# A change to a kernel

A Trainium2 kernel in raw Bass. Each change is traced through the code before it is run; then its result is given, and at the end why.

## The inputs

From the reference program:

~~~python
D_MODEL = 1024
BATCH = 1
SEQ = 256
DEPTH = 2
CONV_WIDTH = D_MODEL // 2
CONV_GROUPS = 8
CONV_KERNEL = 31
N_HEADS = 8
HEAD_DIM = 64
N_KV_HEADS = 2
GQA = N_HEADS // N_KV_HEADS
ATTN_WIDTH = N_HEADS * HEAD_DIM
KV_WIDTH = N_KV_HEADS * HEAD_DIM
MIX_WIDTH = CONV_WIDTH + ATTN_WIDTH
N_BRANCH = 3
IN_WIDTH = 2 * CONV_WIDTH + ATTN_WIDTH + 6 * KV_WIDTH + N_HEADS * N_BRANCH
CMP_BLOCK = 32
CMP_STRIDE = 16
CMP_HIDDEN = 256
SEL_BLOCK = 64
SEL_TOPK = 8
WINDOW = 512
Q_BLOCK = 128
FORCE_BONUS = 1e4
NEG_INF = -1e30
D_FF = 2816
N_EXPERTS = 8
TOP_K = 2
D_FF_EXPERT = 3584
N_DENSE = (DEPTH + 1) // 2
N_MOE = DEPTH // 2
EPS = 1e-6
kernel_name = "hymba_conformer_nsa_moe_block"
_drawn_inputs = setup_inputs
def setup_inputs(seed: int = 0) -> dict:
    key = jax.random.key(seed)
    ks = jax.random.split(key, 32)
    def nrm(k, shape, scale):
        return jax.random.normal(k, shape, jnp.float32) * scale
    L, Dh = DEPTH, HEAD_DIM
    return {
        "x": nrm(ks[0], (BATCH, SEQ, D_MODEL), 1.0),
        "attn_norm_g": 1.0 + nrm(ks[1], (L, D_MODEL), 0.02),
        "w_in": nrm(ks[2], (L, D_MODEL, IN_WIDTH), D_MODEL ** -0.5),
        "conv_dw_w": nrm(ks[3], (L, CONV_KERNEL, CONV_WIDTH), CONV_KERNEL ** -0.5),
        "conv_dw_b": nrm(ks[4], (L, CONV_WIDTH), 0.02),
        "conv_ln_g": 1.0 + nrm(ks[5], (L, CONV_WIDTH), 0.02),
        "conv_ln_b": nrm(ks[6], (L, CONV_WIDTH), 0.02),
        "q_norm_g": 1.0 + nrm(ks[7], (L, Dh), 0.02),
        "k_norm_g": 1.0 + nrm(ks[8], (L, N_BRANCH, Dh), 0.02),
        "cmp_pos_k": nrm(ks[9], (L, CMP_BLOCK, Dh), 0.1),
        "cmp_pos_v": nrm(ks[10], (L, CMP_BLOCK, Dh), 0.1),
        "cmp_k_w1": nrm(ks[11], (L, CMP_BLOCK * Dh, CMP_HIDDEN), (CMP_BLOCK * Dh) ** -0.5),
        "cmp_k_b1": nrm(ks[12], (L, CMP_HIDDEN), 0.02),
        "cmp_k_w2": nrm(ks[13], (L, CMP_HIDDEN, Dh), CMP_HIDDEN ** -0.5),
        "cmp_k_b2": nrm(ks[14], (L, Dh), 0.02),
        "cmp_v_w1": nrm(ks[15], (L, CMP_BLOCK * Dh, CMP_HIDDEN), (CMP_BLOCK * Dh) ** -0.5),
        "cmp_v_b1": nrm(ks[16], (L, CMP_HIDDEN), 0.02),
        "cmp_v_w2": nrm(ks[17], (L, CMP_HIDDEN, Dh), CMP_HIDDEN ** -0.5),
        "cmp_v_b2": nrm(ks[18], (L, Dh), 0.02),
        "w_out": nrm(ks[19], (L, MIX_WIDTH, D_MODEL), MIX_WIDTH ** -0.5),
        "ffn_norm_g": 1.0 + nrm(ks[20], (L, D_MODEL), 0.02),
        "dense_w1": nrm(ks[21], (N_DENSE, D_MODEL, D_FF), D_MODEL ** -0.5),
        "dense_w3": nrm(ks[22], (N_DENSE, D_MODEL, D_FF), D_MODEL ** -0.5),
        "dense_w2": nrm(ks[23], (N_DENSE, D_FF, D_MODEL), D_FF ** -0.5),
        "router_w": nrm(ks[24], (N_MOE, D_MODEL, N_EXPERTS), D_MODEL ** -0.5),
        "moe_w1": nrm(ks[25], (N_MOE, N_EXPERTS, D_MODEL, D_FF_EXPERT), D_MODEL ** -0.5),
        "moe_w3": nrm(ks[26], (N_MOE, N_EXPERTS, D_MODEL, D_FF_EXPERT), D_MODEL ** -0.5),
        "moe_w2": nrm(ks[27], (N_MOE, N_EXPERTS, D_FF_EXPERT, D_MODEL), D_FF_EXPERT ** -0.5),
    }
def setup_inputs(seed=0):
    import zlib
    import numpy as np
    out = dict(_drawn_inputs(seed))
    spreads = {}
    factors = {'q_norm_g': 2.689,
     'k_norm_g': 4.149,
     'cmp_pos_k': 3.113,
     'cmp_k_b1': 8.0,
     'cmp_k_b2': 6.557,
     'cmp_v_b1': 2.822,
     'cmp_v_b2': 3.737}
    for name, (base, spread) in spreads.items():
        noise = np.random.default_rng([zlib.crc32(name.encode()), seed]).standard_normal(out[name].shape)
        drawn = base * np.exp(spread * noise) if base else spread * noise
        out[name] = __import__('jax').numpy.asarray(drawn.astype(out[name].dtype))
    for name, factor in factors.items():
        out[name] = (out[name] * factor).astype(out[name].dtype)
    return out
~~~

## The kernel

This version passes the check below. Parts that the changes do not touch are left out, as marked.

~~~python
from contextlib import ExitStack
import concourse.bass as bass
from concourse import mybir
P = 128
BANK = 512
ALU = mybir.AluOpType
ACT = mybir.ActivationFunctionType
F32 = mybir.dt.float32
F32R = mybir.dt.float32r
I32 = mybir.dt.int32
AX_X = mybir.AxisListType.X
NEG = -1e30
EPS = 1e-6
def hymba_trunk(nc, x, w_in, cmp_k_w1, cmp_v_w1, w_out, dense_w1, dense_w3, dense_w2,
                moe_w1, moe_w3, moe_w2, small, rows, router, out):
    S, D = x.shape
    L = w_in.shape[0]
    CONV = w_out.shape[1] // 2
    HD, KV, G = 64, 2, 4
    H = KV * G
    TAPS = 31
    CMP_BLOCK, CMP_STRIDE = 32, 16
    NCMP = (S - CMP_BLOCK) // CMP_STRIDE + 1
    CPAD = 32
    MC = CPAD + NCMP
# ... lines 26 to 32 left out
    LP = CMP_BLOCK * HD // P
# ... lines 34 to 39 left out
    FCH = FE // BANK
    FB = BANK // P
# ... lines 42 to 45 left out
    col, at = {}, 0
    for name, n in sizes:
        col[name] = at
        at += n
    NSM = at
    assert small.shape[2] == NSM
    SLOTS, SLOT, PIECE, RAW, SPLIT = 4, 8 * BANK, 4 * BANK, 7, 3
    DG = 2 * P
    NDG = FD // DG
# ... lines 55 to 80 left out
    with ctx:
        def sb(name, shape, dt=F32):
            return ctx.enter_context(nc.sbuf_tensor(name, shape, dt))
        def sem(name):
            return ctx.enter_context(nc.semaphore(name))
# ... lines 86 to 95 left out
        par = sb("par", [P, L, NSM])
# ... lines 97 to 99 left out
        before = sb("before", [P, P])
# ... lines 101 to 131 left out
        mixT = attention_phase.enter_context(nc.sbuf_tensor("mixT", [P, KD, S], F32))
# ... lines 133 to 135 left out
        kcT = attention_phase.enter_context(nc.sbuf_tensor("kcT", [P, KV * CPAD], F32))
# ... lines 137 to 143 left out
        z_, qT_, kT_, pt_, u_, y_, sq_, sig_ = carve(
            [NT * ZA, G * S, 2 * S, 2 * 4 * BANK, CC * (PAD + S), CC * S, 2 * BANK, 2 * S])
# ... lines 146 to 163 left out
        probs_early = [spare(0, KV * BANK, 4112) for _ in range(2)]
        spare(2, 2 * LP * 2 * CPAD, 10256)
        blkT = pt_[:, 0:2 * LP * 2 * CPAD].rearrange("p (a l m) -> p a l m", a=2, l=LP)
        probsT_early = spare(2, KV * 2 * BANK, 10256).rearrange("p (b k n) -> p k b n", b=2, k=KV)
        probs_late = [spare(1 + 2 * (n // 2), KV * BANK, (0, 6160, 0, 12304)[1 + 2 * (n // 2)]) for n in range(4)]
        def chunk_part(at):
            return w_split[:, at:at + 2 * KD * P].rearrange("p (a k n) -> p a k n", a=2, k=KD)
        glu_hi = {1: chunk_part(2064), 2: chunk_part(4112)}
        glu_lo = {1: chunk_part(0), 2: chunk_part(6160)}
        z_hi = [w_split[:, at:at + 4 * BANK].rearrange("p (k n) -> p k n", k=4) for at in (2064, 4112)]
        z_lo = [w_split[:, at:at + 4 * BANK].rearrange("p (k n) -> p k n", k=4) for at in (0, 6160)]
        aT_hi, aT_lo = [w_split[:, at:at + KD * S].rearrange("p (k t) -> p k t", k=KD) for at in (8208, 10256)]
        hn_flat = hn[:].rearrange("p i d -> p (i d)")
        zdup = hn_flat[:, 0:NT * 4 * P].rearrange("p (i a e d) -> p i a e d", i=NT, a=4, e=2)
        qn = hn_flat[:, 0:NT * AW].rearrange("p (i g k d) -> p i g k d", i=NT, g=G, k=KV)
        kn = hn_flat[:, NT * AW:NT * AW + NT * 2 * P].rearrange("p (i b k d) -> p i b k d", i=NT, b=2, k=KV)
        probs = [a.rearrange("p (k n) -> p k n", k=KV) for a in probs_early + probs_late]
        free_hn = NT * AW + NT * 2 * P
        negmax, psumr, pscale = [
            hn_flat[:, free_hn + a * 48:free_hn + (a + 1) * 48].rearrange("p (u k g) -> p u k g", k=KV, g=G)
# ... lines 184 to 188 left out
        hT_hi, hT_lo = sb_d("hT_hi", [P, KD, S], F32R), sb_d("hT_lo", [P, KD, S], F32R)
        glu_hi[3], glu_lo[3] = [a[:].rearrange("p k t -> p (k t)").rearrange("p (h k n) -> p h k n", h=2, k=KD)
                                for a in (hT_hi, hT_lo)]
        dact_hi, dact_lo = sb_d("dact_hi", [P, 2, 2, S], F32R), sb_d("dact_lo", [P, 2, 2, S], F32R)
        dsg, dact = sb_d("dsg", [P, 2, 2 * S]), sb_d("dact", [P, 2, 2 * S])
# ... lines 194 to 202 left out
        selT = sb_e("selT", [P, S], F32R)
# ... lines 204 to 207 left out
        bank = [ctx.enter_context(nc.psum_tensor(f"bank{b}", [P, BANK], F32)) for b in range(8)]
        x_loaded, par_loaded = [sem(f"x{i}_loaded") for i in range(NT)], sem("par_loaded")
        glu_arrived = [sem(f"glu{h}_arrived") for h in range(2)]
        slot_arrived = [sem(f"slot{s}_arrived") for s in range(SLOTS)]
        piece_arrived = [sem(f"piece{s}_arrived") for s in range(RAW)]
        const_step, const_ready = sem("const_step"), sem("const_ready")
        pads_ready, mask_ready = sem("pads_ready"), sem("mask_ready")
        ss_ready, ms_ready, rms_ready, hn_ready = sem("ss_ready"), sem("ms_ready"), sem("rms_ready"), sem("hn_ready")
        hT_psum, hT_ready = sem("hT_psum"), sem("hT_ready")
        z_hi_ready, z_lo_ready = sem("z_hi_ready"), sem("z_lo_ready")
        aT_hi_ready, aT_lo_ready, glu_hi_ready, glu_lo_ready = (
            sem("aT_hi_ready"), sem("aT_lo_ready"), sem("glu_hi_ready"), sem("glu_lo_ready"))
        glu_psum, sig_ready, u_ready, conv_step = sem("glu_psum"), sem("sig_ready"), sem("u_ready"), sem("conv_step")
        conv_done = sem("conv_done")
        z_psum, z_ready = sem("z_psum"), sem("z_ready")
        blk_clear = sem("blk_clear")
        zdup_ready, zdup_psum, blk_ready = sem("zdup_ready"), sem("zdup_psum"), sem("blk_ready")
        hid_psum, hid_ready, hidT_psum, hidT_ready = sem("hid_psum"), sem("hid_ready"), sem("hidT_psum"), sem("hidT_ready")
        cmp_psum, vc_ready, kcn_ready, kcT_psum, kcT_ready = (
            sem("cmp_psum"), sem("vc_ready"), sem("kcn_ready"), sem("kcT_psum"), sem("kcT_ready"))
        stat_ready, rstat_ready, cstat_ready, rcstat_ready = (
            sem("stat_ready"), sem("rstat_ready"), sem("cstat_ready"), sem("rcstat_ready"))
# ... lines 230 to 264 left out
        def source(kind, l, c):
            if kind == "win":
                n = min(BANK, w_in.shape[2] - c * BANK)
                return w_in[l, :, c * BANK:c * BANK + n].rearrange("(k p) n -> p k n", p=P), KD, n
            if kind == "cmp":
                w = (cmp_k_w1, cmp_v_w1)[c]
                return w[l].rearrange("(k p) n -> p k n", p=P), LP, HID
# ... lines 272 to 277 left out
        def view(kind, l, c):
            _, k, n = source(kind, l, c)
            return slot(slot_of[kind, l, c])[:, 0:k * n].rearrange("p (k n) -> p k n", k=k)
# ... lines 281 to 285 left out
        def last_read(key):
# ... lines 287 to 289 left out
            return {"win": (glu_psum, CC * (l + 1)) if c < 2 else (z_psum, 6 * l + Z_COUNT[c - 2][1]),
# ... lines 291 to 305 left out
        def exp_count(l, n, kv=KV - 1):
            done = sum(KV * un[3] for un in units[:n])
            return l * sum(KV * un[3] for un in units) + done + (kv + 1) * units[n][3]
        def kv_count(l, n, kv=KV - 1):
            return KV * (NU * l + n) + kv + 1
        GLU_BANK = (0, 6, 7, 5)
        Z_COUNT, Z_BANK = ((5, 6), (1, 2), (3, 4)), ((0, 5), (2, 1), (4, 3))
        MEAN_BANK, VAR_BANK, DEV_BANK = (0, 1), (4, 6), (3, 1)
        ZDUP_BANK, HID_BANK, KC_BANK, CS_BANK = (6, 7), 2, 6, 7
# ... lines 315 to 317 left out
        PT_BANK = ((0, 7), (4, 5), (4, 6), (5, 6), (5, 6), (0, 7))
# ... lines 319 to 330 left out
        def _(sp):
# ... lines 332 to 334 left out
            for key in stream:
                if key in slot_of:
                    n = slot_of[key]
                    parts, dst, arrived = (2 * (n % SLOTS), 2 * (n % SLOTS) + 1), slot(n), slot_arrived[n % SLOTS]
                else:
                    t = piece_of[key]
                    parts, dst, arrived = (place(t),), raw(t), piece_arrived[t % RAW]
# ... lines 342 to 344 left out
                src, k, m = source(*key)
                dst = dst[:, 0:k * m].rearrange("p (k n) -> p k n", k=k)
                if key in halved:
                    sp.dma_start(dst[:, :, 0:S], src[:, :, 0:S]).then_inc(glu_arrived[0], 16)
                    if key[2] == 1:
                        for c in range(2):
                            sp.dma_start(view("win", key[1], c)[:, :, S:BANK],
                                         source("win", key[1], c)[0][:, :, S:BANK]).then_inc(glu_arrived[1], 16)
                else:
                    sp.dma_start(dst, src).then_inc(arrived, 16)
            def stream_expert(j, e, first):
# ... lines 356 to 358 left out
                for m, (kind, c, half) in enumerate(expert_stream):
# ... lines 360 to 365 left out
                    if kind == "e2":
                        src = w2[:, c * FB + 2 * half:c * FB + 2 * half + 2, :]
                        dst = raw(t).rearrange("p (k n) -> p k n", k=2)
                    else:
                        src = (w1 if kind == "e1" else w3)[:, 4 * half:4 * half + 4, c * BANK:(c + 1) * BANK]
                        dst = raw(t).rearrange("p (k n) -> p k n", k=4)
                    sp.dma_start(dst, src).then_inc(piece_arrived[t % RAW], 16)
# ... lines 373 to 387 left out
        def _(pl):
# ... lines 389 to 393 left out
            nc.gpsimd.memset(group_mean[:], 1.0 / HD).then_inc(const_step, 1)
# ... lines 395 to 400 left out
            pl.wait_ge(const_step, 10)
# ... lines 402 to 405 left out
            for m, fill in ((cmask, 0.0), (cneg, NEG)):
                nc.gpsimd.affine_select(out=m[:], in_=m[:], compare_op=ALU.is_ge, fill=fill,
                                        base=-(CMP_BLOCK - 1), pattern=[[P, NT], [-CMP_STRIDE, NCMP]],
# ... lines 409 to 411 left out
            for n, p0 in enumerate((0, HD)):
                pl.wait_ge(const_ready, 5 + n)
                blk = group_mean[p0:p0 + HD, HD - p0:2 * HD - p0]
                nc.gpsimd.memset(blk, 0.0).then_inc(const_ready, 1)
            pl.wait_ge(const_ready, 7)
# ... lines 417 to 419 left out
            for l in range(L):
                def norm(m):
                    for i in range(NT):
                        pl.wait_ge(ms_ready, NT * m + i + 1)
                        nc.gpsimd.tensor_tensor(rms[:, i:i + 1], ss[:, i:i + 1], minus_half[:, 0:1],
                                                ALU.pow).then_inc(rms_ready, 1)
                def squares(h):
                    pl.wait_ge(centred_ready, 2 * l + h + 1)
                    part = slice(2 * h, 2 * h + 2)
                    nc.gpsimd.tensor_tensor(u[:, part, PAD:], y[:, part, :], y[:, part, :],
                                            ALU.mult).then_inc(squares_ready, 1)
                def deviations(h):
                    pl.wait_ge(var_ready, 2 * l + h + 1)
                    c = slice(LN0 + 8 * h, LN0 + 8 * h + 8)
                    nc.gpsimd.tensor_tensor(rstat[:, c], stat[:, c], minus_half[:, 0:8], ALU.pow).then_inc(rvar_ready, 1)
                def qk_deviations(i):
                    pl.wait_ge(stat_ready, NT * l + i + 1)
                    nc.gpsimd.tensor_tensor(rstat[:, 12 * i:12 * i + 12], stat[:, 12 * i:12 * i + 12],
                                            minus_half[:, 0:12], ALU.pow).then_inc(rstat_ready, 1)
                def compressed_deviations():
                    pl.wait_ge(cstat_ready, l + 1)
                    nc.gpsimd.tensor_tensor(cstat[0:MC, 1:2], cstat[0:MC, 0:1], minus_half[0:MC, 0:1],
                                            ALU.pow).then_inc(rcstat_ready, 1)
                def weighted(n, kv):
                    i, b, h0, nh = units[n]
                    keys = (i + 1) * P
                    pl.wait_ge(scale_ready, kv_count(l, n, kv))
                    p3 = probs[n][:, kv, :].rearrange("p (h k) -> p h k", h=nh)
                    nc.gpsimd.tensor_tensor(p3, p3, pscale[:, n, kv, 0:nh].unsqueeze(2).to_broadcast([P, nh, keys]),
                                            ALU.mult).then_inc(p_ready, 1)
                if l > 0:
# ... lines 451 to 456 stand in the diff
                weighted(0, 0)
                squares(0)
                weighted(0, 1)
                weighted(1, 0)
                weighted(1, 1)
                deviations(0)
                weighted(2, 0)
                weighted(2, 1)
# ... lines 465 to 474 left out
        def _(sc):
            sc.dma_start(par[:], small.rearrange("l p n -> p l n")).then_inc(par_loaded, 16)
            sc.dma_start(rows_sb[0:33:32, :], rows[:, :]).then_inc(par_loaded, 16)
            sc.dma_start(router_sb[:], router.rearrange("(k p) e -> p k e", p=P)).then_inc(par_loaded, 16)
            def p_(l, name, i=0, n=1):
                return par[:, l, col[name] + i:col[name] + i + n]
            def square_sum(m, i, n):
# ... lines 482 to 485 left out
                part = slice(n * BANK, (n + 1) * BANK)
# ... lines 487 to 500 left out
            for l in range(L):
                square_sums(2 * l)
                if l == 0:
                    sc.wait_ge(par_loaded, 48)
                    for n in range(L):
                        nc.scalar.mul(q_gain[:, n:n + 1], p_(n, "q_g"), HD ** -0.5).then_inc(act_step, 1)
# ... lines 507 to 511 left out
                def z_high(c, part):
# ... lines 513 to 516 left out
                    wait_slot(sc, "win", l, 2 + c)
                    nc.scalar.copy(z_hi[part], view("win", l, 2 + c)[:, 4 * part:4 * part + 4, :]).then_inc(z_hi_ready, 1)
                def gate_of_glu(c):
# ... lines 520 to 522 left out
                    nc.scalar.activation(sig[:, c % 2, :], bank[GLU_BANK[c]][:, S:2 * S],
                                         ACT.Sigmoid).then_inc(sig_ready, 1)
                def doubled(i):
                    sc.wait_ge(z_ready, 6 * l + Z_COUNT[1][i])
                    src = z[:, i, KC0:KC0 + 4 * HD].rearrange("p (a d) -> p a d", a=4)
                    nc.scalar.copy(zdup[:, i], src.unsqueeze(2).to_broadcast([P, 4, 2, HD])).then_inc(zdup_ready, 1)
# ... lines 529 to 557 left out
                def evacuate_cpT(i):
                    sc.wait_ge(cpT_psum, NT * l + i + 1)
                    nc.scalar.copy(cpT[0:2 * CPAD, i, :], bank[CPT_BANK[i]][0:2 * CPAD, :]).then_inc(cpT_ready, 1)
                def evacuate_pT(n, kv):
                    i, b, h0, nh = units[n]
                    sc.wait_ge(pT_psum, kv_count(l, n, kv))
                    src = bank[PT_BANK[n][kv]][:]
                    if i == 0:
                        nc.scalar.copy(probsT_early[:, kv, b, :], src).then_inc(pT_ready, 1)
                    else:
                        nc.scalar.copy(probsT[:, kv, b, :, h0 * P:(h0 + nh) * P],
                                       src.rearrange("p (k n) -> p k n", k=2)).then_inc(pT_ready, 1)
# ... lines 570 to 581 left out
                def glu_high(c):
                    sc.wait_ge(glu_arrived[c // 2], 32 * (l + 1))
                    for half in range(2):
                        nc.scalar.copy(glu_hi[c][:, half], view("win", l, half)[:, :, c * P:(c + 1) * P]) \
                            .then_inc(glu_hi_ready, 1)
# ... lines 587 to 718 left out
            def pair_of_experts(pair, first=False, last=False):
                for q in range(3, 2 * QB):
                    gathered(pair, q)
                for h in range(PAIR):
                    j = pair, h
                    def used(kind, c, half=1):
                        sc.wait_ge(w_used, nth(j, XS, BASE + xplace[kind, c, half] + 1))
# ... lines 726 to 729 left out
                    for c in range(FCH):
# ... lines 731 to 742 left out
                        if c == 3:
                            sc.wait_ge(selT_psum, nth(j, 1, 1))
                            nc.scalar.copy(selT[:], bank[7][:, 0:S]).then_inc(selT_ready, 1)
                            nc.scalar.copy(slot_weight[:], bank[7][:, S:S + 1]).then_inc(selT_ready, 1)
# ... lines 747 to 771 left out
        def _(dv):
# ... lines 773 to 782 left out
            def mean_square(m, i):
                dv.wait_ge(ss_ready, NH * (NT * m + i + 1))
                V.tensor_scalar(ss[:, i:i + 1], half_ms[:, i, 0:1], half_ms[:, i, 1:2], EPS, ALU.add,
                                ALU.add).then_inc(ms_ready, 1)
# ... lines 787 to 807 left out
            def gained(m, i, h=None):
                l, ffn = divmod(m, 2)
                gain = p_(l, "ffn_g" if ffn else "attn_g", 0, KD)
                for h in range(2) if h is None else (h,):
                    q = 2 * i + h
                    dv.wait_ge(hT_psum, 4 * m + q + 1)
                    V.tensor_tensor(hT[:, 4 * h:4 * h + 4, i * P:(i + 1) * P],
                                    bank[TR_BANK[m % 2][q]][:].rearrange("p (k t) -> p k t", k=4),
                                    gain[:, 4 * h:4 * h + 4].unsqueeze(2).to_broadcast([P, 4, P]),
                                    ALU.mult).then_inc(hT_ready, 1)
            def add_to_x(b, i, n):
                part = x_sb[:, i, n * BANK:(n + 1) * BANK]
                return V.tensor_tensor(part, part, bank[b][:], ALU.add)
            def low_part(t, j=None):
                dv.wait_ge(w_hi_ready, nth(j, XS, t + 1))
                V.tensor_tensor(split_part(1, t), raw(t), split_part(0, t).bitcast(F32),
                                ALU.subtract).then_inc(w_lo_ready, 1)
            conv_n = [0]
            def eidx_less():
                V.tensor_scalar(eidx[:], eidx[:], -float(E), None, ALU.add).then_inc(eidx_ready, 1)
            for l in range(L):
                if l == 0:
                    normalise(0)
                def glu(c):
                    dv.wait_ge(sig_ready, CC * l + c + 1)
                    V.tensor_tensor(u[:, c, PAD:], bank[GLU_BANK[c]][:, 0:S], sig[:, c % 2, :], ALU.mult).then_inc(u_ready, 1)
                tap_of, last_step = [0] * CC, [0] * CC
                def next_tap(c):
                    tap = tap_of[c]
                    w = p_(l, "conv_w", c * TAPS + tap)
                    if tap == 0:
                        dv.wait_ge(u_ready, CC * l + c + 1)
                        V.tensor_scalar(y[:, c, :], u[:, c, 0:S], w, p_(l, "conv_b", c), ALU.mult,
                                        ALU.add).then_inc(conv_step, 1)
                    else:
                        dv.wait_ge(conv_step, last_step[c])
                        V.scalar_tensor_tensor(out=y[:, c, :], in0=u[:, c, tap:tap + S], scalar=w,
                                               in1=y[:, c, :], op0=ALU.mult, op1=ALU.add).then_inc(conv_step, 1)
# ... lines 846 to 852 left out
                def attention_low(i, h):
                    part = (slice(None), slice(4 * h, 4 * h + 4), slice(i * P, (i + 1) * P))
                    dv.wait_ge(aT_hi_ready, 4 * l + 2 * i + h + 1)
                    V.tensor_tensor(aT_lo[part], hT[part], aT_hi[part].bitcast(F32), ALU.subtract) \
                        .then_inc(aT_lo_ready, 1)
                def z_low(c, part):
                    dv.wait_ge(z_hi_ready, 4 * l + 2 * (1 - c) + part + 1)
                    V.tensor_tensor(z_lo[part], view("win", l, 2 + c)[:, 4 * part:4 * part + 4, :],
                                    z_hi[part].bitcast(F32), ALU.subtract).then_inc(z_lo_ready, 1)
                def glu_low(c):
                    for half in range(2):
                        dv.wait_ge(glu_hi_ready, 6 * l + 2 * (c - 1) + half + 1)
                        V.tensor_tensor(glu_lo[c][:, half], view("win", l, half)[:, :, c * P:(c + 1) * P],
                                        glu_hi[c][:, half].bitcast(F32), ALU.subtract).then_inc(glu_lo_ready, 1)
# ... lines 867 to 882 stand in the diff
                                         zsq[:, i, :].rearrange("p (h d) -> p h d", d=HD), AX_X, ALU.add))
                    V.tensor_scalar(stat[:, i * 12:(i + 1) * 12], stat[:, i * 12:(i + 1) * 12], 1.0 / HD, EPS,
                                    ALU.mult, ALU.add).then_inc(stat_ready, 1)
                def normalised_z(i):
                    dv.wait_ge(rstat_ready, NT * l + i + 1)
                    rs = rstat[:, i * 12:i * 12 + 8].rearrange("p (k g) -> p k g", k=KV)
                    for kv in range(KV):
                        V.tensor_tensor(qn[:, i, :, kv, :],
                                        z[:, i, kv * G * HD:(kv + 1) * G * HD].rearrange("p (g d) -> p g d", g=G),
                                        rs[:, kv, :].unsqueeze(2).to_broadcast([P, G, HD]),
                                        ALU.mult).then_inc(qkn_ready, 1)
                    for b, k0 in enumerate((KS0, KW0)):
                        V.tensor_tensor(kn[:, i, b], z[:, i, k0:k0 + P].rearrange("p (k d) -> p k d", k=KV),
                                        rstat[:, i * 12 + 8 + 2 * b:i * 12 + 10 + 2 * b].unsqueeze(2)
                                        .to_broadcast([P, KV, HD]), ALU.mult).then_inc(qkn_ready, 1)
                def compressed_keys():
                    dv.wait_ge(cmp_psum, l + 1)
                    V.tensor_copy(vc[0:MC, :], bank[KC_BANK][0:MC, HD:2 * HD]).then_inc(vc_ready, 1)
                    link(V.tensor_copy(kcn[0:MC, 0, :], bank[KC_BANK][0:MC, 0:HD]))
                    link(V.tensor_tensor(kcn[0:MC, 1, :], kcn[0:MC, 0, :], kcn[0:MC, 0, :], ALU.mult))
                    link(V.tensor_reduce(cstat[0:MC, 0:1], kcn[0:MC, 1, :], AX_X, ALU.add))
                    V.tensor_scalar(cstat[0:MC, 0:1], cstat[0:MC, 0:1], 1.0 / HD, EPS, ALU.mult, ALU.add) \
# ... lines 905 to 909 left out
                def finished_ck():
                    dv.wait_ge(kcT_psum, l + 1)
                    for kv in range(KV):
                        r, c = slice(kv * HD, (kv + 1) * HD), slice(kv * CPAD, kv * CPAD + NCMP)
                        o = slice(P + kv * CPAD, P + kv * CPAD + NCMP)
                        V.tensor_scalar(kcT[r, c], bank[KC_BANK][r, o], par[r, l, col["k_g"]:col["k_g"] + 1], None,
# ... lines 916 to 931 left out
                def centred(h):
                    dv.wait_ge(mean_psum, 2 * l + h + 1)
                    part = y[:, 2 * h:2 * h + 2, :]
                    V.tensor_tensor(part, part, bank[MEAN_BANK[h]][:].rearrange("p (c t) -> p c t", c=2),
                                    ALU.subtract).then_inc(centred_ready, 1)
                def variances(h):
                    dv.wait_ge(var_psum, 2 * l + h + 1)
                    V.tensor_scalar(stat[:, LN0 + 8 * h:LN0 + 8 * h + 8], bank[VAR_BANK[h]][:, 0:8], EPS, None,
                                    ALU.add).then_inc(var_ready, 1)
# ... lines 941 to 945 left out
                cpi = cp[:].rearrange("p i g k c -> p i (g k) c")[:, :, :, 0:NCMP]
                cflat = cp[:].rearrange("p i g k c -> p (i g k) c")[:, :, 0:NCMP]
                def compressed_scores():
                    dv.wait_ge(cs_psum, l + 1)
                    cps = bank[CS_BANK][:].rearrange("p (i h c) -> p i h c", i=NT, c=CPAD)[:, :, :, 0:NCMP]
                    link(V.tensor_tensor(cpi, cps, cneg[:].unsqueeze(2).to_broadcast([P, NT, H, NCMP]), ALU.add))
                    link(V.tensor_reduce(cmx[:], cflat, AX_X, ALU.max))
                    V.tensor_tensor(cflat, cflat, cmx[:].unsqueeze(2).to_broadcast([P, NT * H, NCMP]),
                                    ALU.subtract).then_inc(cs_ready, 1)
                def compressed_probs():
                    dv.wait_ge(cexp_ready, l + 1)
                    link(V.tensor_tensor(cpi, cpi, cmask[:].unsqueeze(2).to_broadcast([P, NT, H, NCMP]), ALU.mult))
                    link(V.tensor_reduce(csum[:], cflat, AX_X, ALU.add))
# ... lines 959 to 961 left out
                    for i in range(NT):
                        gv = gates[:, i, :].rearrange("p (k g b) -> p g k b", k=KV, g=G)[:, :, :, 0]
# ... lines 964 to 966 left out
                    V.tensor_tensor(cflat, cflat, crs[:].unsqueeze(2).to_broadcast([P, NT * H, NCMP]),
# ... lines 968 to 972 left out
                def split_low(i, h):
                    part = (slice(None), slice(4 * h, 4 * h + 4), slice(i * P, (i + 1) * P))
                    dv.wait_ge(hTs_hi, 2 * i + h + 1)
                    V.tensor_tensor(hT_lo[part], hT[part], hT_hi[part].bitcast(F32), ALU.subtract) \
                        .then_inc(hTs_ready, 1)
                attention_low(0, 0)
                attention_low(0, 1)
                attention_low(1, 0)
                attention_low(1, 1)
# ... lines 982 to 988 stand in the diff
                conv_taps(0, range(0, 2))
                z_low(1, 0)
                conv_taps(0, range(2, 6))
                z_low(1, 1)
                conv_taps(0, range(6, 7))
                glu(2)
                conv_taps(0, range(7, 9))
# ... lines 996 to 1145 left out
            V.tensor_tensor(r_(5), r_(1), r_(4), ALU.add).then_inc(chosen_ready, 1)
            V.tensor_tensor(rv[:, 2, :], rv[:, 1, :], rv[:, 0, :], ALU.subtract).then_inc(lse_ready, 1)
            def token_low(q):
                i, h = divmod(q, 2)
                dv.wait_ge(h_hi_ready, q + 1)
                V.tensor_tensor(h_lo[:, i, h * BANK:(h + 1) * BANK], bank[HBACK_BANK[q]][:],
                                h_hi[:, i, h * BANK:(h + 1) * BANK].bitcast(F32), ALU.subtract).then_inc(h_split, 1)
# ... lines 1153 to 1187 left out
            def scaled_low(j):
                dv.wait_ge(selT_ready, nth(j, 2, 0))
                for n in range(NH):
                    dv.wait_ge(ye_hi_ready, nth(j, NH, n + 1))
                    V.scalar_tensor_tensor(out=ye_lo[:, n * BANK:(n + 1) * BANK], in0=bank[5 + n][:],
                                           scalar=slot_weight[:, 0:1],
                                           in1=ye_hi[:, n * BANK:(n + 1) * BANK].bitcast(F32),
                                           op0=ALU.mult, op1=ALU.subtract).then_inc(ye_lo_ready, 1)
# ... lines 1196 to 1200 left out
            def pair_of_experts(pair, first=False, last=False):
                for h in range(PAIR):
                    j = pair, h
                    def used(kind, c, half=1):
                        dv.wait_ge(w_used, nth(j, XS, BASE + xplace[kind, c, half] + 1))
                    def actT_low(c):
                        dv.wait_ge(actT_hi_ready, nth(j, FCH, c + 1))
                        V.tensor_tensor(actT_lo[:, c % 2, :], bank[4][:], actT_hi[:, c % 2, :].bitcast(F32),
                                        ALU.subtract).then_inc(actT_ready, 1)
                    done = SPLIT if first and h == 0 else 0
                    for c in range(FCH):
# ... lines 1212 to 1226 left out
                        if c == 0 and not (first and h == 0):
# ... lines 1228 to 1247 left out
        def _(pe):
# ... lines 1249 to 1260 left out
            def product(dst, lhs, rhs, chunks, upper=None):
                for n, k in enumerate(chunks):
                    if upper and n == KD // 2:
                        pe.wait_ge(*upper)
                    last = T.matmul(dst, lhs(k), rhs(k), start=(n == 0), stop=(n == len(chunks) - 1))
                return last
            for l in range(L):
# ... lines 1268 to 1275 left out
                def z_product(c, i):
                    if i == 0:
                        wait_slot(pe, "win", l, 2 + c)
                    w, r = view("win", l, 2 + c), slice(i * P, (i + 1) * P)
                    dst = bank[Z_BANK[c][i]][:, 0:w.shape[2]]
                    if c == 2:
                        product(dst, lambda k: hT[:, k, r], lambda k: w[:, k, :], range(KD)).then_inc(z_psum, 1)
                        return
                    for part in range(2):
                        pe.wait_ge(z_lo_ready, 4 * l + 2 * (1 - c) + part + 1)
                        for k in range(4 * part, 4 * part + 4):
                            hi, lo = z_hi[part][:, k % 4, :], z_lo[part][:, k % 4, :]
                            T.matmul(dst, aT_hi[:, k, r], hi, start=(k == 0), stop=False)
                            T.matmul(dst, aT_hi[:, k, r], lo, start=False, stop=False)
                            last = T.matmul(dst, aT_lo[:, k, r], hi, start=False, stop=(k == KD - 1))
                    last.then_inc(z_psum, 1)
                def glu_product(c):
                    if c % 2 == 0:
                        pe.wait_ge(glu_arrived[c // 2], 32 * (l + 1))
                    if c == 1:
                        pe.wait_ge(aT_lo_ready, 4 * (l + 1))
                    if c in glu_hi:
                        for half in range(2):
                            pe.wait_ge(glu_lo_ready, 6 * l + 2 * (c - 1) + half + 1)
                            dst, hi, lo = bank[GLU_BANK[c]][:, half * S:(half + 1) * S], glu_hi[c][:, half], glu_lo[c][:, half]
                            for k in range(KD):
                                T.matmul(dst, hi[:, k, :], aT_hi[:, k, :], start=(k == 0), stop=False)
                                T.matmul(dst, hi[:, k, :], aT_lo[:, k, :], start=False, stop=False)
                                last = T.matmul(dst, lo[:, k, :], aT_hi[:, k, :], start=False, stop=(k == KD - 1))
                        last.then_inc(glu_psum, 1)
                        return
                    for half in range(2):
                        w = view("win", l, half)
                        last = product(bank[GLU_BANK[c]][:, half * S:(half + 1) * S],
                                       lambda k: w[:, k, c * P:(c + 1) * P], lambda k: hT[:, k, :], range(KD),
                                       (hT_ready, 4 * (2 * l + 1)) if c == 0 and half == 0 else None)
                    last.then_inc(glu_psum, 1)
                def transpose_zdup(a):
                    for kv in range(KV):
                        for i in range(NT):
                            last = T.transpose(bank[ZDUP_BANK[a]][:, kv * S + i * P:kv * S + (i + 1) * P],
# ... lines 1317 to 1319 left out
                def compress():
                    rows_of = [bank[HID_BANK][a * HD:(a + 1) * HD, 0:HID] for a in range(2)]
                    w = [view("cmp", l, a) for a in range(2)]
                    for k in range(LP):
                        for a in range(2):
                            T.matmul(rows_of[a], blkT[:, a, k, :], w[a][:, k, :], start=(k == 0), stop=False)
                    for a in range(2):
                        last = T.matmul(rows_of[a], ones[r0:r0 + 1, 0:HD], rows_sb[r0:r0 + 1, a * HID:(a + 1) * HID],
# ... lines 1328 to 1335 left out
                def compress_second():
                    pe.wait_ge(hidT_ready, l + 1)
                    for a in range(2):
                        dst = bank[KC_BANK][0:MC, a * HD:(a + 1) * HD]
                        for k in range(2):
                            w2 = par[:, l, col["w2"] + (2 * a + k) * HD:col["w2"] + (2 * a + k + 1) * HD]
                            T.matmul(dst, hidT[:, k, a * HD:a * HD + MC], w2, start=(k == 0), stop=False)
                        last = T.matmul(dst, ones[r0:r0 + 1, 0:MC],
                                        rows_sb[r0:r0 + 1, 2 * HID + a * HD:2 * HID + (a + 1) * HD],
# ... lines 1345 to 1362 left out
                def compressed_score():
                    for i in range(NT):
                        for g in range(G):
                            o = (i * G + g) * KV * CPAD
                            last = T.matmul(bank[CS_BANK][:, o:o + KV * CPAD], qT[:, g, i * P:(i + 1) * P], kcT[:],
                                            start=True, stop=True)
                    last.then_inc(cs_psum, 1)
                def score(n):
                    i, b, h0, nh = units[n]
                    keys = (i + 1) * P
                    for kv in range(KV):
                        T.matmul(bank[S_BANK[n][kv]][:], ident_r[:],
                                 causal_r[:, 2 * P - keys:].unsqueeze(1).to_broadcast([P, nh, keys]),
                                 start=True, stop=False)
                    for h in range(nh):
                        for kv in range(KV):
                            r = slice(kv * HD, (kv + 1) * HD)
# ... lines 1380 to 1393 left out
                def values(i):
                    pe.wait_ge(pT_ready, kv_count(l, last_unit[i]))
                    rows_of = [slice(kv * HD, (kv + 1) * HD) for kv in range(KV)]
                    for kv in range(KV):
                        c = slice(kv * CPAD, kv * CPAD + NCMP)
                        T.matmul(bank[O_BANK[i]][rows_of[kv], :], vc[c, :], cpT[c, i, :], start=True, stop=False)
                    for b in range(2):
                        for k in range(i + 1):
                            for kv in range(KV):
                                v0 = (VS0, VW0)[b] + kv * HD
                                p_t = probsT_early[:, kv, b, :] if i == 0 else probsT[:, kv, b, k, :]
                                last = T.matmul(bank[O_BANK[i]][rows_of[kv], :], z[:, k, v0:v0 + HD], p_t,
                                                start=False, stop=(b == 1 and k == i))
                    last.then_inc(o_psum, 1)
                def transpose_cp(i):
                    for g in range(G):
                        last = T.transpose(bank[CPT_BANK[i]][0:2 * CPAD, g * P:(g + 1) * P],
# ... lines 1411 to 1427 left out
                def spread_deviations(h):
                    pe.wait_ge(rvar_ready, 2 * l + h + 1)
                    for c in range(2):
                        for i in range(NT):
                            for g in range(2):
                                o = LN0 + 8 * h + 2 * (2 * i + c) + g
                                last = T.matmul(bank[DEV_BANK[h]][g * HD:(g + 1) * HD, c * S + i * P:c * S + (i + 1) * P],
                                                rstat[:, o:o + 1].to_broadcast([P, HD]), ident[:],
# ... lines 1436 to 1438 left out
                def project(i, n, chunks):
                    w = view("wout", l, n)
# ... lines 1441 to 1454 left out
                z_product(0, 0)
                pe.wait_ge(zdup_ready, NT * (l + 1))
                pe.wait_ge(u_ready, CC * l + 2)
                transpose_zdup(0)
                pe.wait_ge(u_ready, CC * l + 3)
                transpose_zdup(1)
                pe.wait_ge(u_ready, CC * l + 4)
                z_product(0, 1)
# ... lines 1463 to 1469 stand in the diff
                transpose_k(0)
                pe.wait_ge(z_ready, 6 * l + 3)
                transpose_q(0)
                pe.wait_ge(z_ready, 6 * l + 4)
                transpose_k(1)
                pe.wait_ge(z_ready, 6 * l + 5)
                transpose_q(1)
                transpose_hid()
# ... lines 1478 to 1489 left out
                pe.wait_ge(kcT_ready, KV * (l + 1))
# ... lines 1491 to 1590 left out
                if l == 0:
                    keep_busy(3, 20)
                    pe.wait_ge(hTs_ready, 3)
                    def up(kind, g):
# ... lines 1595 to 1599 left out
                        for f in range(2):
                            dst = bank[(4 if kind == "d1" else 6) + g % 2][:, f * S:(f + 1) * S]
# ... lines 1602 to 1609 left out
                    def down(g):
# ... lines 1611 to 1617 left out
                        for f, n, i in order:
                            first, end = g == 0 and f == 0, g == NDG - 1 and f == 1
                            c = slice(n * BANK, (n + 1) * BANK)
                            dst, r = bank[2 * n + i][:], slice(i * P, (i + 1) * P)
# ... lines 1622 to 1639 left out
            def gather(q):
                (low, part), b = XE_PART[q], XE_BANK[q]
                src = (h_hi, h_lo)[low]
# ... lines 1643 to 1668 left out
            def pair_of_experts(pair, first=False, last_pair=False):
                for h in range(PAIR):
# ... lines 1671 to 1676 left out
                    def up(kind, c):
                        dst = bank[(0 if kind == "e1" else 2) + c % 2][:]
                        if kind == "e1" and c >= 2:
                            pe.wait_ge(act_ready, nth(j, FCH, c - 1))
                        for half in range(2):
                            if h == 0 and kind == "e1" and c == 0:
                                pe.wait_ge(xe_ready, pair * (2 * QB) + (half + 1) * QB)
# ... lines 1684 to 1698 left out
                    def down(c, half):
                        pe.wait_ge(actT_ready, nth(j, FCH, c + 1))
                        hi, lo = split_piece("e2", c, half, 2)
                        for k in range(2):
                            f = slice((2 * half + k) * P, (2 * half + k + 1) * P)
                            first, end = c == 0 and half == 0 and k == 0, c == FCH - 1 and half == 1 and k == 1
                            for n in range(NH):
                                dst, r = bank[5 + n][:], slice(n * BANK, (n + 1) * BANK)
# ... lines 1707 to 1765 left out
def kernel(**inputs):
# ... lines 1767 to 1771 left out
    B, S, D = a["x"].shape
    L, P = a["w_in"].shape[0], 128
    HD, KV, G = 64, 2, 4
# ... lines 1775 to 1790 left out
    rows = np.concatenate([a["cmp_k_b1"], a["cmp_v_b1"], a["cmp_k_b2"], a["cmp_v_b2"]], axis=1)
    wo = a["w_out"]
    half = wo.shape[1] // 2
# ... lines 1794 to 1809 left out
~~~

## The check

Each version is built for the chip and then run in the instruction-level simulator with its race detector on. The run must end, and the outputs must be finite and agree with the reference within bounds. A version can fail by a data race, a semaphore race, a deadlock, NaN or inf, wrong values, a read of memory that it has not written, or a refusal by the build. The simulator fills memory that was never written with NaN and refuses most reads of bytes that still belong to an earlier tile.

## Change 1, to the kernel above

~~~diff
--- before.py
+++ after.py
@@ -451,6 +451,10 @@
                     pl.wait_ge(w_used, BASE)
                 nc.gpsimd.memset(blkT[:], 0.0).then_inc(blk_clear, 1)
                 norm(2 * l)
+                for half in range(2):
+                    pl.wait_ge(glu_hi_ready, 6 * l + 5 + half)
+                    nc.gpsimd.tensor_tensor(glu_lo[3][:, half], view("win", l, half)[:, :, 3 * P:4 * P],
+                                            glu_hi[3][:, half].bitcast(F32), ALU.subtract).then_inc(glu_lo_ready, 1)
                 qk_deviations(0)
                 qk_deviations(1)
                 compressed_deviations()
@@ -867,16 +871,16 @@
                 def blocks(a):
                     dv.wait_ge(blk_clear, l + 1)
                     dv.wait_ge(zdup_psum, 2 * l + a + 1)
-                    for kv in range(KV):
-                        for q in range(2):
-                            r = slice(q * HD, (q + 1) * HD)
-                            src = bank[ZDUP_BANK[a]][r, kv * S:(kv + 1) * S].rearrange("p (c o e) -> p c o e", e=2, o=8)
-                            for half in range(2):
-                                dst = blkT[r, a, 8 * half:8 * half + 8, kv * CPAD:kv * CPAD + NCMP]
-                                V.tensor_tensor(dst, src[:, half:half + NCMP, :, q].rearrange("p c o -> p o c"),
-                                                par[r, l, col["pos"] + a * LP + 8 * half:
-                                                    col["pos"] + a * LP + 8 * half + 8].unsqueeze(2)
-                                                .to_broadcast([HD, 8, NCMP]), ALU.add).then_inc(blk_ready, 1)
+                    for q in range(2):
+                        r = slice(q * HD, (q + 1) * HD)
+                        for kv in range(KV):
+                            dst = blkT[r, a, :, kv * CPAD:kv * CPAD + NCMP]
+                            first = bank[ZDUP_BANK[a]][r, kv * S + q:kv * S + q + 1]
+                            rows = bass.AP(tensor=first.tensor, offset=first.offset,
+                                           ap=[list(first.ap[0]), [2, LP], [CMP_STRIDE, NCMP]])
+                            V.tensor_tensor(dst, rows,
+                                            par[r, l, col["pos"] + a * LP:col["pos"] + (a + 1) * LP].unsqueeze(2)
+                                            .to_broadcast([HD, LP, NCMP]), ALU.add).then_inc(blk_ready, 1)
                 def square_sums_z(i):
                     dv.wait_ge(zsq_ready, 3 * (NT * l + i + 1))
                     link(V.tensor_reduce(stat[:, i * 12:(i + 1) * 12],
@@ -982,7 +986,6 @@
                 glu_low(1)
                 glu_low(2)
                 glu(0)
-                glu_low(3)
                 for _ in range(3):
                     next_tap(0)
                 glu(1)
@@ -1463,7 +1466,7 @@
                 pe.wait_ge(par_loaded, 48)
                 wait_slot(pe, "cmp", l, 0)
                 wait_slot(pe, "cmp", l, 1)
-                pe.wait_ge(blk_ready, 16 * l + 16)
+                pe.wait_ge(blk_ready, 8 * l + 8)
                 pe.wait_ge(z_ready, 6 * l + 1)
                 compress()
                 pe.wait_ge(z_ready, 6 * l + 2)
~~~

### Trace

**Step 1. The diff, hunk by hunk.**
- Hunk 1, Pool: after `norm(2 * l)`, two `tensor_tensor` subtracts write `glu_lo[3]`. They wait on `glu_hi_ready` at 6l+5 and 6l+6, and each adds 1 to `glu_lo_ready`.
- Hunk 2, DVE: `blocks(a)` loses its `half` loop. A hand-built `bass.AP` over `ZDUP_BANK[a]` feeds `blkT`, and `blk_ready` rises once per (q, kv).
- Hunk 3, DVE: `glu_low(3)` goes.
- Hunk 4, PE: the `blk_ready` wait becomes `8 * l + 8`.

**Step 2. Hunk 2, addresses.** LP = 32·64/128 = 16 and NCMP = (256−32)/16+1 = 15. The old source, for l' = 8·half+o and column m, is kv·S + 16(half+m) + 2o + q = kv·S + 16m + 2l' + q. The new pattern has base kv·S+q and dims `[2, LP]`, `[CMP_STRIDE, NCMP]`, giving kv·S + q + 2l' + 16m.
- First element, kv=0, q=0: column 0 in both.
- Middle, kv=1, q=1, l'=9 (half=1, o=1), m=4: old 256+16·5+2+1 = 339; new 256+1+18+64 = 339.
- Last, kv=1, q=1, l'=15, m=14: 256+1+30+224 = 511, the last column of a 512-column bank.

The pattern stays within the row. `list(first.ap[0])` keeps the partition step and the count of 64, so partitions come from dim 0 alone, as the Trainium skill's SBUF page requires. Output, PSUM source and broadcast position table are all [64, 16, 15]. Old and new position columns agree: `a * LP + 8 * half + o` equals `a * LP + l'`. Values match.

**Step 3. Hunk 2, legality and names.** One PSUM tensor input and one SBUF input on VectorE is legal; the PSUM page allows at most one PSUM tensor input. The output is SBUF, and its partition range `r` matches both inputs, starting at 0 or 64. `rows` and `first` are assigned inside `blocks`, so they are local there; the kernel argument `rows`, used in ScalarE's `rows_sb` DMA, is untouched. `blkT` is cleared on Pool, and `dv.wait_ge(blk_clear, l + 1)` remains in front. `zdup_psum` is still waited at 2l+a+1.

**Step 4. Hunks 2 and 4, counts.** Old: 2 (a) · 2 (kv) · 2 (q) · 2 (half) = 16 per layer. New: 2 · 2 · 2 = 8. The PE wait is 8 at l=0 and 16 at l=1, the full totals, and only DVE is seen to raise this semaphore. Any other `blk_ready` wait in an omitted line cannot be checked. The printed pair agrees.

**Step 5. Hunk 1, operands.** The inputs are SBUF fp32: `view("win", l, half)[:, :, 384:512]` is [128, 8, 128], and `glu_hi[3][:, half]` and `glu_lo[3][:, half]` have the same shape. GpSimd may read and write SBUF; no PSUM operand appears. The arithmetic is what `glu_low(3)` did on DVE.

Is the source loaded? The c=3 columns lie at or above S, and `glu_high(3)` waits for `glu_arrived[3 // 2]`, that is index 1, at 32(l+1), the full total of two DMAs at 16. Waiting on `glu_hi_ready` therefore carries the load. The slot is released by `(glu_psum, CC * (l + 1))`, after PE's c=3 product, which follows these writes. That closes the source.

**Step 6. Hunk 1, reuse of `glu_lo[3]`.** It aliases `hT_lo`, read in the layer 0 dense phase. At l=1 Pool first passes `norm(2)`, which waits `ms_ready`; those mean squares concern x after the dense result has been added, so the PE reads should be finished by then. The exact chain is in omitted lines. No clash shows.

**Step 7. Hunk 1, Pool's own queue.** Could the new wait close a cycle? At l=0 Pool needs five and then six `glu_hi_ready` increments from ScalarE. The printed `glu_high` needs only the DMA arrival. `qk_deviations(0)` now sits behind it, but that needs z, which PE computes after glu work. ScalarE's call order is omitted; the printed lines give no cycle.

**Step 8. `glu_lo_ready` now has two producers.** DVE, in order, runs `glu_low(1)` and `glu_low(2)`, four increments. Pool makes two. PE's consumer is `pe.wait_ge(glu_lo_ready, 6 * l + 2 * (c - 1) + half + 1)`: at l=0, thresholds 1, 2 for c=1; 3, 4 for c=2; 5, 6 for c=3. Before the change all six came from one DVE queue in that order, so a value identified which half had landed.

Does anything hold Pool's increments until DVE's four are made? Pool's only gate is `pl.wait_ge(glu_hi_ready, 6 * l + 5 + half)`. ScalarE alone raises that semaphore, once per `glu_high` half. Value 5 says the first four ScalarE copies and the first half of `glu_high(3)` are done; it says nothing of `glu_low`. DVE waits on that same semaphore, but ScalarE does not wait on DVE within `glu_high`: its one wait is `glu_arrived`, raised by DMA. `glu_hi[3]` has its own buffer, so no reuse of `glu_hi[1]` or `glu_hi[2]` would force an order either.

**Step 9. A concrete schedule at l=0.** Pool, finished with `norm(0)`, sits at the wait for 5. DVE has done `glu_low(1)`, so the value is 2, and is still computing `glu_low(2)` half 0. ScalarE finishes the first half of `glu_high(3)`, Pool subtracts, and `glu_lo_ready` becomes 3. PE's wait for 3 (c=2, half 0) passes on Pool's increment, while `glu_lo[2][:, 0]` is still being written. PE then reads those bytes in `T.matmul(dst, lo[:, k, :], ...)`. Conversely, threshold 5 may be met with only one Pool half. Even if timing happens to favour DVE, the wait at 3 can be met by two unordered increments.

**Step 10. Could an unseen order save it?** An order exists if ScalarE's `glu_high(3)` call follows something that implies `glu_low(2)` is complete, such as `gate_of_glu(2)`, which would depend on PE's c=2 product. The call sequence is omitted. Before the change DVE ran `glu_low(3)` ahead of `glu(1)`; a `glu_high(3)` placed after the c=2 gate would have stalled DVE's conv work behind it, so such a placement is not suggested by the printed order. `gate_of_glu(0)` in front would not help, since the c=0 product does not use `glu_lo`.

**Step 11. Hunk 3.** Removing `glu_low(3)` takes away its own `glu_hi_ready` waits and its two increments only. `glu(1)` still waits `sig_ready`, and the taps use `conv_step`. The totals remain six per layer, so no wait starves.

**Step 12. Weighing.** The block rewrite is value-exact and its counts agree. The fault met first is the shared `glu_lo_ready`: PE's waits at 6l+1 to 6l+6 can be satisfied by either DVE or Pool increments, with no printed order between the two engines. A data race on `glu_lo[1]` or `glu_lo[2]` is its consequence. The forecast is a semaphore race; the remaining doubt is the omitted ScalarE order.

Verdict before the run: it fails with a semaphore race (chance of passing: 12 in 100).

### Result

The version failed with a semaphore race.

~~~text
SemaphoreRace: Pool (I-869) increments semaphore 131:glu_lo_ready from 4 to 5 and is not ordered after PE (I-6427)'s wait for it >= 1, which can be met by DVE (I-3596) (incremented it to 1) and also by this update: on hardware the wait may pass after either.
~~~

## Trying a fix

Step 8 found it: Pool's update of `glu_lo_ready`, here 4 to 5, waits only on `glu_hi_ready`, so nothing orders it after DVE's four. PE's wait for 1, met by DVE's first, could count Pool's. Pool must wait for `6 * l + 4` first.

~~~diff
--- before.py
+++ after.py
@@ -452,4 +452,5 @@
                 nc.gpsimd.memset(blkT[:], 0.0).then_inc(blk_clear, 1)
                 norm(2 * l)
+                pl.wait_ge(glu_lo_ready, 6 * l + 4)
                 for half in range(2):
                     pl.wait_ge(glu_hi_ready, 6 * l + 5 + half)
~~~

Pool's two increments now follow DVE's four, so waits up to 6l+4 count only DVE and the last two need Pool. DVE's `glu_low(1)` and `glu_low(2)` need no later Pool work, so no cycle shows. The next layer's DVE increments likely follow through the residual and `norm`. The remaining risk is the left-out ScalarE order, or a fault in the block rewrite that the race hid. Chance of passing: 86 in 100.

The patched version passed the check.

The run bears out the order added: the patched version passed, though it was not run on a chip. The wait cures the fault but adds more order than needed: Pool's subtracts for `glu_lo[3]` can no longer overlap DVE's low parts. "Pool must wait" is too strong; a semaphore of its own for Pool's two increments, awaited by PE for c=3, is another place to mend. "count only DVE" holds within a layer: at l=1 the waits also count Pool's two from l=0. The residual path rested on left-out lines.

## Why change 1 failed

The deciding rule comes from how a wait for at least a count works: on `glu_lo_ready`, where every increment is 1, an increment that the wait did not count is safe only when it is ordered after the wait, or after the increments that the wait counted. Before the change one DVE queue made all six increments in order, which gave the second kind of order.

A chip is likely harmed too (not run): if Pool gets ahead, PE multiplies `glu_lo[1]` or `glu_lo[2]` before DVE has written it. The Trainium skill's overview says engines synchronize only through semaphores.

The trace in hindsight. The cause was reached. Step 8 decided it. Step 9's example uses the wait for 3; the message names an earlier wait, the same fault.

Two points are false. The first is in Step 9: "Conversely, threshold 5 may be met with only one Pool half" is offered as a hazard. At l=0 the first wait for c=3 needs only the first Pool half, and DVE alone can supply no more than four, so this case is harmless. The second is Step 12's range, which is too wide: the wait for 6l+6 needs all six increments, so neither engine can meet it in place of the other.

Steps 6, 7 and 10 rested on left-out lines; Step 10's placement argument was a guess. The message settles its doubt: no order protected the wait. The patched version's pass shows no deadlock from Pool's waits in the simulator, and the block rewrite, which it keeps, gave no fault there.

To carry over. When part of a counted sequence moves to another engine, check whether its increments still land on the old semaphore; if nothing orders the moved increments after the waits they could meet, or after the increments those waits count, a threshold no longer says which piece is ready.
